# Modulated transformer layer with attention, gated MLP and sixteen-expert routed feed-forward

A Trainium2 kernel in Tile, and a series of changes to it. Each change is traced through the code, then its result is given.

The kernel runs one layer on 512 tokens: modulated projections, an attention branch and a gated MLP branch, a gated merge, an output projection into `xacc`, and a routed feed-forward of 16 experts with 64 slots each. For each expert, one-hot matmuls gather rows, `up_half` and `down` stream 24 weight blocks through a ring of SBUF slots, and for all but the last expert `put_back` and `add_rows` scatter the result into `xacc`, one expert late. The last expert is accumulated in PSUM on top of `xacc` by `preset` and `finish`, save for one half tile that `add_last` adds, then normalised and stored by `close`. Small tiles come from `sm` with six slots, PSUM tiles from `psb` with four and `ps2` with two. Tile orders the engines from the accesses to these tiles, while `need` in `runs` places each weight load behind the last `take` of the slots it overwrites.

## The inputs

The reference program's inputs, by name, type and shape:

~~~text
x: float32 [1, 512, 1024]
c: float32 [1, 1024]
ctx: float32 [1, 256, 1024]
c_ctx: float32 [1024]
w_ada: float32 [1, 1024, 6144]
b_ada: float32 [1, 6144]
norm1_g: float32 [1, 1024]
w_in: float32 [1, 1024, 5632]
b_merge_gate: float32 [1, 2048]
gmlp_ln_g: float32 [1, 1024]
gmlp_ln_b: float32 [1, 1024]
w_spatial: float32 [1, 8, 128, 128]
b_spatial: float32 [1, 8, 128]
attn_sink: float32 [1, 16]
w_proj_a: float32 [1, 1024, 1024]
w_proj_b: float32 [1, 1024, 1024]
w_out: float32 [1, 1024, 1024]
norm2_g: float32 [1, 1024]
w_router: float32 [1, 1024, 16]
w_exp_gate: float32 [1, 16, 1024, 2048]
w_exp_up: float32 [1, 16, 1024, 2048]
w_exp_down: float32 [1, 16, 2048, 1024]
final_g: float32 [1024]
~~~

## The kernel

This version passes the check below. Parts that the changes do not touch are left out, as marked.

~~~python
import numpy as np
import concourse.bass as bass
import concourse.tile as tile
from concourse import mybir
F32 = mybir.dt.float32
F32R = mybir.dt.float32r
AF = mybir.ActivationFunctionType
ALU = mybir.AluOpType
AX = mybir.AxisListType
PSUM = bass.MemoryType.PSUM
P = 128
D = 1024
T = 512
NT = 4
CT = 2
KD = 8
H = 16
G = 4
DH = 64
E = 16
CAP = 64
DE = 2048
EPS = 1e-6
NEG = -1e30
NS = 26
KEEP = 24
PARTS = (0, 9, 11, 15, 24)
SLOTS = (
# ... lines 29 to 37 left out
TAB_MASK = 0
TAB_C = 1152
TAB_S = 1408
TAB_IOTA = 1664
TAB_ID = 1728
TAB_N = 1856
C_BADA = 0
C_N1 = 16
C_C = 24
C_CCTX = 32
C_BG = 40
C_N2 = 56
C_LG = 64
C_LB = 72
C_FG = 80
C_N = 88
C_FIRST = 40
def shape_tables():
# ... lines 56 to 71 left out
    iota = np.tile(np.arange(1, CAP + 1, dtype=np.float32), (P, 1))
    return np.concatenate([mask.reshape(P, -1), cos.reshape(P, -1), sin.reshape(P, -1),
                           iota, np.eye(P, dtype=np.float32)], axis=1).astype(np.float32)
def bc_rows(ap1d, n):
    return bass.AP(tensor=ap1d.tensor, offset=ap1d.offset, ap=[[0, P], [1, n]])
def layer(tc, I, out, dbg=None):
# ... lines 78 to 80 left out
    with ExitStack() as st:
        cp = st.enter_context(tc.tile_pool(name="cp", bufs=1))
        sm = st.enter_context(tc.tile_pool(name="sm", bufs=6))
        tiny = st.enter_context(tc.tile_pool(name="tiny", bufs=12))
        psb = st.enter_context(tc.tile_pool(name="psb", bufs=4, space=PSUM))
        ps2 = st.enter_context(tc.tile_pool(name="ps2", bufs=2, space=PSUM))
# ... lines 87 to 89 left out
        slot_pools = {i: (slots if i < KEEP else st).enter_context(tc.tile_pool(name=f"slot{i}", bufs=1))
                      for i in (*range(KEEP, NS), *range(KEEP))}
        def W(dt=F32):
            return slot_pools[next(homes)].tile([P, 2048], dt, name="w")
        def S(dt=F32):
            return sm.tile([P, 512], dt, name="s")
        def V(n=4):
            t = tiny.tile([P, 16], F32, name="v")
            return t[:, :n]
        def B(dt=F32):
            return psb.tile([P, 512], dt, name="b")
        def B2():
            return ps2.tile([P, 1024], F32, name="b2")
        def split(hi, lo, raw, eng=dve):
            act.activation(hi, raw, AF.Copy)
            eng.tensor_tensor(lo, raw, hi.bitcast(F32), ALU.subtract)
        def mm3(o, sh, sl, mh, ml, first, last):
            pe.matmul(o, sh, mh, start=first, stop=False)
            pe.matmul(o, sh, ml, start=False, stop=False)
            pe.matmul(o, sl, mh, start=False, stop=last)
        tab = W()
        tab2 = cp.tile([P, TAB_N - TAB_IOTA], F32, name="tab2")
# ... lines 112 to 117 left out
        idr = cp.tile([P, P], F32R, name="idr")
        dve.tensor_copy(idr, idt)
        mhalf = cp.tile([P, 1], F32, name="mhalf")
# ... lines 121 to 123 left out
        silu_c = cp.tile([P, KD], F32, name="silu_c")
        vT = cp.tile([P, C_N], F32, name="vT")
        modT = cp.tile([P, 16, 2], F32, name="modT")
        sink = cp.tile([P, H], F32, name="sink")
# ... lines 128 to 184 left out
        def prep_tile(i):
            c, f = divmod(i, 2)
            if c >= 30 or i in tiles:
                return
            load(c)
            hl_ = W(F32R)
            rv = raws[c].rearrange("p (k c) -> p k c", k=KD)[:, :, f * P:(f + 1) * P]
            hi, lo = [hl_[:, x * D:(x + 1) * D].rearrange("p (k c) -> p k c", k=KD) for x in range(2)]
            split(hi, lo, rv)
            tiles[i] = (hi, lo)
# ... lines 195 to 204 left out
        def load_ada(h):
            for i in range(4):
                w = W()
                for j in range(2):
                    k = 2 * i + j
                    wv = w[:, j * D:(j + 1) * D].rearrange("p (m c) -> p m c", m=2)
                    src = I["w_ada"][0, k * P:(k + 1) * P, 0:2048].rearrange("p (m a c) -> a p m c", m=2, a=2)[h]
                    sp.dma_start(wv, src)
                ada[h, i] = w
# ... lines 214 to 223 left out
        def rstd_of(ss, n):
            m = V(1)
            dve.tensor_scalar(m, ss, 1.0 / n, EPS, ALU.mult, ALU.add)
            r = V(1)
            gp.tensor_tensor(r, m, mhalf, ALU.pow)
            return r
        def sum_sq(xt):
            scr = B2()
            ss = V(1)
            act.activation(scr, xt, AF.Square, accum_out=ss)
            return ss
        def scale_rows(xt, ss):
            r = rstd_of(ss, D)
            dve.tensor_scalar(xt, xt, r, None, ALU.mult)
# ... lines 238 to 244 left out
        def mod_rows(h, i):
            if i == 0:
                pms[h] = b2m[:, :512] if h else B()
            for m in range(2):
                for j in range(2):
                    o = 32 * (2 * j + m)
                    pe.matmul(pms[h][o:o + 32, :], sT[:, 2 * i + j, :], ada[h, i][:, j * D + m * 512:j * D + (m + 1) * 512],
                              start=(i == 0), stop=(i == 3))
# ... lines 253 to 269 left out
        def mod_x(h, preps=0):
            for k in range(4 * h, 4 * h + 5):
                if k < 4 * h + 4:
                    dve.tensor_scalar(hr(k), hr(k), modT[:, 8 + k, 0:1], modT[:, k, 0:1], ALU.mult, ALU.add)
                    act.activation(hh(k), hr(k), AF.Copy)
                    if k % 4 < preps:
                        prep(0, 0)
                if k > 4 * h:
                    dve.tensor_tensor(hl(k - 1), hr(k - 1), hh(k - 1).bitcast(F32), ALU.subtract)
        cr, chi, clo = W(), W(F32R), W(F32R)
        def mod_ctx(h):
            for k in range(4 * h, 4 * h + 4):
                c = slice(k * 256, (k + 1) * 256)
                dve.tensor_scalar(cr[:, c], cr[:, c], modT[:, 8 + k, 1:2], modT[:, k, 1:2], ALU.mult, ALU.add)
            c = slice(h * D, (h + 1) * D)
            split(chi[:, c], clo[:, c], cr[:, c])
# ... lines 286 to 301 left out
        KS = {}
        def stack_keys(kt, src):
            kh, kl = S(F32R), S(F32R)
            KS[kt] = (kh, kl)
            khv = kh[:, :512].rearrange("p (g x d) -> p g x d", g=G, x=2)
            klv = kl[:, :512].rearrange("p (g x d) -> p g x d", g=G, x=2)
            sb_ = src.rearrange("p (g d) -> p g d", g=G)[:, :, None, :].to_broadcast([P, G, 2, DH])
            act.activation(khv, sb_, AF.Copy, scale=0.125)
            for x in range(2):
                dve.scalar_tensor_tensor(klv[:, :, x, :], src.rearrange("p (g d) -> p g d", g=G), 0.125,
                                         khv[:, :, x, :].bitcast(F32), ALU.mult, ALU.subtract)
        def turn_keys(kt):
            for x, kk in enumerate(KS.pop(kt)):
                p = B(F32R)
                for g in range(G):
                    pe.transpose(p[:, g * P:(g + 1) * P], kk[:, g * P:(g + 1) * P], idr)
                if kt < 2:
                    d = K2[2].rearrange("p (x g j q) -> p x g j q", x=2, g=G, j=2)[:, x, :, kt, :]
                else:
                    d = K2[x].rearrange("p (g j q) -> p g j q", g=G, j=NT)[:, :, kt - 2, :]
                act.activation(d, p.bitcast(F32).rearrange("p (g q) -> p g q", g=G), AF.Copy)
        def turn_rows():
            p = B2()
            n = C_N - C_FIRST
            pe.transpose(p[:, :n], rows2, idt[:n, :n])
            dve.tensor_copy(vT[:, C_FIRST:], p[:, :n])
        def turn_ctx():
            for i in range(4):
                p = B2()[:, :512]
                for j in range(2):
                    for t in range(CT):
                        k = 2 * i + j
                        pe.transpose(p[:, (2 * j + t) * P:(2 * j + t + 1) * P],
                                     xc[:, t * D + k * P:t * D + (k + 1) * P], idt)
                if i % 2:
                    act.activation(cr[:, i * 512:(i + 1) * 512], p, AF.Copy)
                else:
                    dve.tensor_copy(cr[:, i * 512:(i + 1) * 512], p)
# ... lines 340 to 344 left out
        for t in range(NT + 1):
            if t < NT:
                x_r[t] = rstd_of(x_ss[t], D)
            if t == NT - 1:
                dve.tensor_copy(vT[:, :C_FIRST], pv[:, :C_FIRST])
            if t:
                dve.tensor_scalar(xt_(t - 1), xt_(t - 1), x_r[t - 1], None, ALU.mult)
        act.activation(silu_c, vT[:, C_C:C_C + 8], AF.Silu)
        act.activation(sT[:, :, 0:1], silu_c[:, :, None], AF.Copy)
        act.activation(sT[:, :, 1:2], vT[:, C_CCTX:C_CCTX + 8, None], AF.Silu)
        for k in range(KD):
            p = B()
# ... lines 357 to 378 left out
        def project(kt, k):
            wh, wl = split_done[k // 4]
            if kt < 2:
                c0 = k * 256 + kt * P
                a, b = chi[:, c0:c0 + P], clo[:, c0:c0 + P]
            else:
                a, b = hh(k)[:, (kt - 2) * P:(kt - 1) * P], hl(k)[:, (kt - 2) * P:(kt - 1) * P]
            mm3(kp(kt), a, b, wh[:, k % 4, :], wl[:, k % 4, :], k == 0, k == KD - 1)
# ... lines 387 to 402 left out
        todo = [0, 1, 2, 3]
        mod_cols(1, lambda: [project(0, todo.pop(0)) for _ in range(2)])
        mod_x(1)
        kps[1] = B2()
# ... lines 407 to 412 left out
        def key_tile(kt):
            act.activation(vv[:, kt], kp(kt)[:, 256:].rearrange("p (g d) -> p g d", g=G), AF.Copy)
            if kt < 2:
                stack_keys(kt, kp(kt)[:, :256])
            else:
                kr = S()
                rope(kr[:, :256], kp(kt)[:, :256], kt - 2, G)
                stack_keys(kt, kr[:, :256])
# ... lines 421 to 428 left out
        QT = {}
        def project_tiles(ci, evict, ahead):
            for t in range(NT):
                wh, wl = split_done[ci]
                p = B()
                for k in range(KD):
                    mm3(p[:, :256], hh(k)[:, t * P:(t + 1) * P], hl(k)[:, t * P:(t + 1) * P],
                        wh[:, k, :], wl[:, k, :], k == 0, k == KD - 1)
                    if k % 2:
                        if stages:
                            stages.pop(0)()
                        if k == 1:
                            ahead(t)
# ... lines 442 to 456 left out
                def parts():
                    act.activation(q2v[:, :, 0, :], qrv, AF.Copy)
                    eng.tensor_tensor(q2v[:, :, 1, :], qrv, q2v[:, :, 0, :].bitcast(F32), ALU.subtract)
                def turn():
                    pt_ = B(F32R)
                    for h in range(4):
                        pe.transpose(pt_[:, h * P:(h + 1) * P], q2[:, h * P:(h + 1) * P], idr)
                    act.activation(qv[:, :, t * P:(t + 1) * P],
                                   pt_.bitcast(F32).rearrange("p (h t) -> p h t", h=4), AF.Copy)
                return [lambda: rope(qr[:, :256], p[:, :256], t, 4, eng), parts, lambda: None, turn]
            return project_tiles(ci, evict, lambda t: prep(ci + 1, t))
        VA = []
# ... lines 469 to 472 left out
            def evict(t, p):
                d = VA[t // 2][:, (t % 2) * D + c * 256:(t % 2) * D + (c + 1) * 256]
                return [lambda: act.activation(d, p[:, :256], AF.Copy)]
            def ahead(t):
                if c < 3:
                    prep(ci + 1, t)
                elif t in (0, 2):
                    prep_tile(20 + t // 2)
            return project_tiles(ci, evict, ahead)
        yb = []
        SMX = {}
        lg_slots = [W() for _ in range(3)]
        lg_bufs = [lg_slots[i // 3][:, (i % 3) * 644:(i % 3 + 1) * 644] for i in range(8)]
        def attn_scores(g, n):
# ... lines 487 to 492 left out
            for r in range(4):
# ... lines 494 to 504 left out
                dve.tensor_tensor_reduce(s[:, :w_], p[:, 256:256 + w_], mask[:, c0:c0 + w_],
                                         -1.0, sk, ALU.add, ALU.min, mx[:, r:r + 1])
                sm_t.append(s)
                yield
        def attn_exp(g, n):
            sm_t, mx, kts = SMX[g, n]
            w_ = len(kts) * P + 1
            den = V(4)
            SMX[g, n] += (den,)
            for r in range(4):
                act.activation(sm_t[r][:, :w_], sm_t[r][:, :w_], AF.Exp, bias=mx[:, r:r + 1], scale=-1.0,
                               accum_out=den[:, r:r + 1])
                yield
# ... lines 518 to 529 left out
        def attn_out(g, blk):
            sm_t, mx, kts, den = SMX.pop((g, blk))
            if g % 2 == 0 and blk == 0:
                yb.append(W())
            y = B()
            ss = {}
            def weigh(j):
                s = ss.pop(j)
                for h in range(2):
                    pe.matmul(y[h * 64:(h + 1) * 64, :256], vv[:, kts[j], g, :], s[:, h * 256:(h + 1) * 256],
                              start=(j == 0), stop=(j == len(kts) - 1))
# ... lines 541 to 559 left out
        def filler():
            for g in range(1, G):
                yield from q_chunk(g)
            for c in range(4):
                yield from va_chunk(c)
# ... lines 565 to 597 left out
        while stages:
            stages.pop(0)()
        wsp, wst = W(), None
        wsr = wsp[:, :D].rearrange("p (g q) -> p g q", g=8)
# ... lines 602 to 613 left out
        def fold_bias():
            for a in range(2):
                p = B()
                pe.matmul(p, ones, wsT[:, a * 4:a * 4 + 4, :], start=True, stop=True)
                for g in range(a * 4, a * 4 + 4):
                    dve.scalar_tensor_tensor(bsp[:, g, :], p[:, g % 4 * P:(g % 4 + 1) * P], vT[:, C_LB + g:C_LB + g + 1],
                                             bsp[:, g, :], ALU.mult, ALU.add)
        va = lambda t: VA[t // 2][:, (t % 2) * D:(t % 2 + 1) * D]
        def ln_tile(t):
            act.activation(va(t), va(t), AF.Gelu_apprx_tanh)
            bs = V(12)
            for a in range(2):
                dve.bn_stats(bs[:, a * 6:a * 6 + 6], va(t)[:, a * 512:(a + 1) * 512])
            mv = V(2)
            dve.bn_aggr(mv, bs)
            m, r = V(1), V(1)
            dve.tensor_scalar(m, mv[:, 1:2], EPS, None, ALU.add)
            gp.tensor_tensor(r, m, mhalf, ALU.pow)
            dve.tensor_scalar(va(t), va(t), mv[:, 0:1], r, ALU.subtract, ALU.mult)
        ya_hi, ya_lo = [W(F32R), W(F32R)], [W(F32R), W(F32R)]
        us = {}
        def u_tile(g):
            wh, wl = tiles[20 + g]
            p = B()
            for k in range(KD):
                mm3(p, wh[:, k], wl[:, k], hh(k), hl(k), k == 0, k == KD - 1)
            prep_tile(22 + g)
            load((22 + g) // 2 + 1)
            us[g] = S()
            act.activation(us[g][:, :512], p, AF.Gelu_apprx_tanh)
        def mix_tile(g):
            u = us.pop(g)
            pmx = B()
            for n in range(NT):
                pe.matmul(pmx[:, n * P:(n + 1) * P], va(n)[:, g * P:(g + 1) * P], wsT[:, g, :], start=True, stop=True)
            tmp = S()
            dve.scalar_tensor_tensor(tmp[:, :512].rearrange("p (n q) -> p n q", n=NT),
                                     pmx.rearrange("p (n q) -> p n q", n=NT), vT[:, C_LG + g:C_LG + g + 1],
                                     bsp[:, g, None, :].to_broadcast([P, NT, P]), ALU.mult, ALU.add)
            dve.tensor_tensor(u[:, :512], u[:, :512], tmp[:, :512], ALU.mult)
            split(ya_hi[g // 4][:, (g % 4) * T:(g % 4 + 1) * T], ya_lo[g // 4][:, (g % 4) * T:(g % 4 + 1) * T],
                  u[:, :512])
        ln_tile(0)
# ... lines 657 to 668 left out
        sh2c, a2c, g2c = [cp.tile([P, KD], F32, name=n) for n in ("sh2c", "a2c", "g2c")]
        macc = {}
        a2x, sh2x, n2x = vT[:, 0:KD], vT[:, KD:2 * KD], vT[:, 3 * KD:4 * KD]
        sp.dma_start(n2x.rearrange("p (h j) -> p h j", h=2), I["norm2_g"][0].rearrange("(h p j) -> p h j", h=2, j=4))
        adas = {}
        def mod_load(i):
            if i >= 16:
                return
            h, k = divmod(i, KD)
            if k == 0:
                macc[h] = W()
                gp.memset(macc[h], 0.0)
                sp.dma_start(macc[h][0:1, :], I["b_ada"][0:1, 2048 + h * 2048:4096 + h * 2048])
            adas[i] = W()
            sp.dma_start(adas[i], I["w_ada"][0, k * P:(k + 1) * P, 2048 + h * 2048:4096 + h * 2048])
        def mod_step(i):
            h, k = divmod(i, KD)
            w = adas.pop(i)
            for a in range(2):
                c = slice(a * D, (a + 1) * D)
                dve.scalar_tensor_tensor(macc[h][:, c], w[:, c], silu_c[:, k:k + 1], macc[h][:, c], ALU.mult, ALU.add)
        msum = {}
        def mod_sum(h):
# ... lines 692 to 694 left out
            if h == 0:
                for a in range(2):
                    p = B()
                    c = slice(a * 512, (a + 1) * 512)
                    pe.matmul(p, ones, m[:, c], start=True, stop=True)
                    dve.tensor_copy(g1b[:, c], p)
            p = B()
            for j in range(4):
                pe.matmul(p[32 * j:32 * j + 32, :], ones[:, :32], m[:, j * 512:(j + 1) * 512], start=True, stop=True)
            msum[h] = S()
            dve.tensor_copy(msum[h], p)
        def mod_turn(h):
            by_4 = lambda v: v.rearrange("p (j q) -> p j q", q=4)
            def turned(cols):
                p = B()
                for q in range(4):
                    pe.transpose(p[:, q * P:(q + 1) * P], msum[h][:, cols(q)], idt)
                return p.rearrange("p (q j c) -> p j q c", q=4, j=4)[:, :, :, 0]
            pv = turned(lambda q: slice(q * P, (q + 1) * P))
            px = turned(lambda q: slice(q, 512, 4))
            if h == 0:
                dve.tensor_copy(by_4(sh2c), pv[:, 2:])
                dve.tensor_copy(by_4(sh2x), px[:, 2:])
            else:
                dve.scalar_tensor_tensor(by_4(a2x), px[:, :2], 1.0, by_4(n2x), ALU.add, ALU.mult)
                dve.scalar_tensor_tensor(by_4(a2c), pv[:, :2], 1.0, by_4(vT[:, C_N2:C_N2 + KD]), ALU.add, ALU.mult)
                dve.tensor_copy(by_4(g2c), pv[:, 2:])
                wt = S()[:, :KD * E].rearrange("p (k e) -> p k e", k=KD)
                dve.tensor_tensor(wt, wr, sh2c[:, :, None].to_broadcast([P, KD, E]), ALU.mult)
                dve.tensor_tensor(wr, wr, a2c[:, :, None].to_broadcast([P, KD, E]), ALU.mult)
                dve.tensor_reduce(part, wt.rearrange("p k e -> p e k"), axis=AX.X, op=ALU.add)
        pos = cp.tile([P, NT, E], F32, name="pos")
        part = pos[:, 1]
        def shift_logits():
            ones = S()[:, :P]
            gp.memset(ones, 1.0)
            p = B()
            pe.matmul(p[:, :E], ones, part, start=True, stop=True)
            dve.tensor_copy(lc, p[:, :E])
        mA = [W(), W()]
# ... lines 735 to 739 left out
        wr = cp.tile([P, KD, E], F32, name="wr")
        lc = cp.tile([P, E], F32, name="lc")
        sp.dma_start(wr, I["w_router"][0].rearrange("(k p) e -> p k e", p=P))
        mod_load(0)
        for side in range(2):
            yh, yl = (yah, yal) if side == 0 else (ybh, ybl)
            for c in range(4):
                i0 = 28 + side * 16 + 4 * c
                if side == 1 and c % 2 == 0:
                    mg_hi.append(W(F32R))
                    mg_lo.append(W(F32R))
                zs = []
                for u_ in range(4):
                    f = 2 * c + u_ % 2
                    wh, wl = tiles[i0 + u_]
                    p = B()
                    ah, al = (hh, hl) if u_ < 2 else (yh, yl)
                    for k in range(KD):
                        mm3(p, wh[:, k], wl[:, k], ah(k), al(k), k == 0, k == KD - 1)
                    prep_tile(i0 + u_ + 2)
                    load((i0 + u_ + 2) // 2 + 1)
                    if side == 0:
                        mod_load(c * 4 + u_ + 1)
                    if side == 1 and c == 0 and u_ == 0:
                        yb_hi, yb_lo = [W(F32R), W(F32R)], [W(F32R), W(F32R)]
                        for i in range(2):
                            split(yb_hi[i], yb_lo[i], yb[i])
                    if u_ < 2:
                        z = S()
                        zs.append(z)
                        act.activation(z, p, AF.Sigmoid, bias=vT[:, C_BG + side * 8 + f:C_BG + side * 8 + f + 1])
                    else:
                        z = zs[u_ - 2]
# ... lines 773 to 775 left out
                        else:
                            dve.tensor_tensor(z, p, z, ALU.mult)
                            dve.tensor_tensor(z, m, z, ALU.add)
                            split(mg_hi[f // 4][:, (f % 4) * T:(f % 4 + 1) * T],
                                  mg_lo[f // 4][:, (f % 4) * T:(f % 4 + 1) * T], z)
                    if side == 0:
                        mod_step(c * 4 + u_)
                    if (side, c, u_) in ((0, 2, 1), (1, 0, 1)):
                        mod_sum(side)
                    if (side, c, u_) in ((0, 2, 2), (1, 0, 2)):
                        mod_turn(side)
                    if (side, c, u_) == (1, 2, 1):
                        shift_logits()
                    if side == 1 and c == 3 and u_ in (1, 2):
                        for q in range(4):
                            prep(29 + u_, q)
        blocks = []
        for e in range(E):
            for w in ("w_exp_gate", "w_exp_up"):
                for q in range(2):
                    blocks.append((I[w][0, e, q * 512:(q + 1) * 512].rearrange("(p j) c -> p (j c)", j=4), 4))
            for q in range(2):
                blocks.append((I["w_exp_down"][0, e, q * D:(q + 1) * D].rearrange("(p j) d -> p (j d)", j=8), 4))
        NP = E * 24
        GATE, ROWS = 15, 0
        later = [i for i in range(KEEP) if i != GATE]
        home = list(range(KEEP)) + later
        while len(home) < NP:
            home += later[2:]
        parts = {}
        def slot(i, n=1):
            a = max(p for p in PARTS if p <= i)
            return parts[a][:, (i - a) * 2048:(i - a + n) * 2048]
        def longest(t):
            if t < KEEP:
                return 4
            if t < 48 or t >= NP - 12:
                return 1
            return 2 if t < 96 else 4
        runs = []
        t, before = 0, {}
        for src, m in blocks:
            a = 0
            while a < m:
                n = 1
                while a + n < m and n < longest(t) and home[t + n] == home[t] + n and home[t + n] not in PARTS:
                    n += 1
                need = max(before.get(home[t + x], -1) for x in range(n)) + 1
                runs.append((t, n, src[:, a * 2048:(a + n) * 2048], need))
                for x in range(n):
                    before[home[t + x]] = t + x
                a, t = a + n, t + n
        runs = iter(runs)
        coming = [next(runs)]
        def load_runs(wanted):
            while coming and wanted(coming[0]):
                t, n, src, _ = coming.pop()
                sp.dma_start(slot(home[t], n), src)
                coming.extend([r for r in [next(runs, None)] if r])
        def open_ring():
            slots.close()
            for a, b in zip(PARTS, PARTS[1:]):
                pool = st.enter_context(tc.tile_pool(name=f"part{a}", bufs=1, reuse_waits="tile"))
                parts[a] = pool.tile([P, (b - a) * 2048], F32, name="part")
            load_runs(lambda r: r[0] < KEEP)
        mgh = lambda k: mg_hi[k // 4][:, (k % 4) * T:(k % 4 + 1) * T]
        mgl = lambda k: mg_lo[k // 4][:, (k % 4) * T:(k % 4 + 1) * T]
        acc = [W(), W()]
        xacc = lambda t: acc[t // 2][:, (t % 2) * D:(t % 2 + 1) * D]
        for t in range(NT):
            sp.dma_start(xacc(t), I["x"][0, t * P:(t + 1) * P, :])
        load(32)
        load(33)
        xnw = []
        xn = lambda t: xnw[t // 2][:, (t % 2) * D:(t % 2 + 1) * D]
        rstd2 = cp.tile([P, NT], F32, name="rstd2")
        aff = cp.tile([P, NT, E], F32, name="aff")
        def out_cols(t, c0, n, hooks):
            p = B()[:, :n]
            for k in range(KD):
                wh, wl = split_done[30 + c0 // 512 * 2 + k // 4]
                c = slice(c0 % 512, c0 % 512 + n)
                mm3(p, mgh(k)[:, t * P:(t + 1) * P], mgl(k)[:, t * P:(t + 1) * P], wh[:, k % 4, c], wl[:, k % 4, c],
                    k == 0, k == KD - 1)
                if k + 1 in hooks:
                    hooks[k + 1]()
            return p
        def add_cols(t, c0, n, p):
            c = slice(c0, c0 + n)
            u = S()[:, :n]
            dve.tensor_tensor(u, p, g1b[:, c], ALU.mult)
            dve.tensor_tensor(xacc(t)[:, c], xacc(t)[:, c], u, ALU.add)
            scr = S()
            s1 = V(1)
            act.activation(scr[:, :n], xacc(t)[:, c], AF.Square, accum_out=s1)
            return s1
        def add_squares(t, c0, n, s1):
            m = V(1)
            if t in MS:
                dve.scalar_tensor_tensor(m, s1, 1.0 / D, MS[t], ALU.mult, ALU.add)
            else:
                dve.tensor_scalar(m, s1, 1.0 / D, EPS, ALU.mult, ALU.add)
            MS[t] = m
            if c0 + n == D:
                gp.tensor_tensor(rstd2[:, t:t + 1], m, mhalf, ALU.pow)
        MS = {}
        XT = {}
        lgb = [B2(), B2()]
        lg = lambda t: lgb[t // 2][:, (t % 2) * 512:(t % 2) * 512 + E]
        def turn_cols(t, c0, n, eng):
            p = B()
            for k in range(n // P):
                pe.transpose(p[:, k * P:(k + 1) * P], xacc(t)[:, c0 + k * P:c0 + (k + 1) * P], idt)
            XT[t, c0] = S()
            if eng is act:
                act.activation(XT[t, c0][:, :n], p[:, :n], AF.Copy)
            else:
                dve.tensor_copy(XT[t, c0][:, :n], p[:, :n])
        strips = {}
        fold = pos[:, 0]
        dve.tensor_reduce(fold, idt.rearrange("p (j c) -> p c j", j=4)[:, :E], axis=AX.X, op=ALU.add)
        def logit_cols(t, c0, n):
            x = XT.pop((t, c0))
            if n == 512:
                p = B()
                w = wr.rearrange("p k e -> p (k e)")
                for k in range(4):
                    pe.matmul(p[32 * k:32 * k + 32, :P], w[:, k * E:k * E + 32], x[:, k * P:(k + 1) * P],
                              start=True, stop=True)
                dve.tensor_copy(x[:, :P], p[:, :P])
                strips[t] = x
# ... lines 907 to 910 left out
        def add_strips(t):
            pe.matmul(lg(t), strips.pop(t)[:, :P], fold, start=True, stop=False)
        cur = [S(), S()]
        def soft_exp(t):
            l = V(E)
            dve.scalar_tensor_tensor(l, lg(t), rstd2[:, t:t + 1], lc, ALU.mult, ALU.add)
            nm = V(1)
            dve.tensor_reduce(nm, l, axis=AX.X, op=ALU.max, negate=True)
            ex, sm_ = V(E), V(1)
            act.activation(ex, l, AF.Exp, bias=nm, accum_out=sm_)
            return ex, sm_
        def soft_end(t, ex, sm_):
            rs = V(1)
            dve.reciprocal(rs, sm_)
            dve.tensor_scalar(aff[:, t, :], ex, rs, None, ALU.mult)
        def turn_aff(ts):
            p = B()
            for t in ts:
                pe.transpose(p[:E, t * P:(t + 1) * P], aff[:, t, :], idt)
            c = slice(ts[0] * P, (ts[-1] + 1) * P)
            if len(ts) > 1:
                act.activation(cur[0][:E, c], p[:E, c], AF.Copy)
            else:
                dve.tensor_copy(cur[0][:E, c], p[:E, c])
        def keep_warm(after, n=3):
            w = B()
            pe.matmul(w[:8, :8], after[:E, :8], one_t[:, :8], start=True, stop=True)
            w = B()
            for _ in range(n):
                pe.matmul(w, idr, idr[:, None, :].to_broadcast([P, 4, P]), start=True, stop=True)
        one_t = S()[:E]
        gp.memset(one_t, 1.0)
        act.activation(V(1), mhalf, AF.Exp)
        units = [(t, c0, n) for c0, n in ((0, 512), (512, 256), (768, 256)) for t in range(NT)]
        for i, (t, c0, n) in enumerate(units):
# ... lines 946 to 949 left out
            p = out_cols(t, c0, n, hooks)
            soft = soft_exp(t - 1) if c0 == 768 and t else None
            s1 = add_cols(t, c0, n, p)
            if soft:
# ... lines 954 to 975 left out
        for a in range(2):
            c = slice(a * 256, (a + 1) * 256)
            dve.tensor_tensor_scan(cs[:E, c], one_t[:, c], sel[:E, c], cs[:E, 255:256] if a else 0.0, ALU.mult, ALU.add)
            if a == 0:
                keep_warm(cs, 2)
# ... lines 981 to 985 left out
        XE = {}
        def one_hot(e, scale=None):
            oh = S()[:, :512].rearrange("p (t s) -> p t s", t=NT)
            for t in range(NT):
                o = oh[:, t].rearrange("p (h s) -> p h s", h=2)
                if scale is None:
                    dve.tensor_scalar(o, iota, pos[:, t, e:e + 1], None, ALU.is_equal)
                else:
                    dve.tensor_scalar(o, iota, pos[:, t, e:e + 1], scale[:, t:t + 1], ALU.is_equal, ALU.mult)
            return oh
        def to_modulated(e, p, ks, c0=0):
            for k in ks:
                j, h = k % 4, k // 4
                dve.tensor_scalar(XE[e][0][:, j, h], p[:, j * P - c0 + h * CAP:j * P - c0 + (h + 1) * CAP],
                                  a2x[:, k:k + 1], sh2x[:, k:k + 1], ALU.mult, ALU.add)
        def by_feature():
            return S()[:, :512].rearrange("p (j h s) -> p j h s", j=4, h=2)
        def gather_first():
            oh = one_hot(0, rstd2)
            ps, xe = [B(), B()], S()
            XE[0] = by_feature(), None
            def part(a, t):
                for h in range(2):
                    x = xacc(t)[:, h * 512:(h + 1) * 512].rearrange("p (c b j) -> p b c j", b=2, j=2)[:, a]
                    pe.matmul(ps[a][h * 64:(h + 1) * 64, :256], oh[:, t, :64], x,
                              start=(t == 0), stop=(t == NT - 1))
            for a, t in ((0, 0), (1, 0), (0, 1), (1, 1), (0, 2), (0, 3)):
                part(a, t)
            dve.tensor_copy(xe[:, :P], ps[0][:, :P])
            act.activation(xe[:, P:256], ps[0][:, P:256], AF.Copy)
            part(1, 2)
            part(1, 3)
            act.activation(xe[:, 256:512], ps[1][:, :256], AF.Copy)
            pt = [B(), B()]
            for j in range(4):
                c = slice(j // 2 * 256 + j % 2, (j // 2 + 1) * 256, 2)
                pe.transpose(pt[j // 2][:, j % 2 * P:(j % 2 + 1) * P], xe[:, c], idt)
            for ks in ((0, 1), (2, 3), (4, 5), (6, 7)):
                a = ks[0] // 2 % 2
                to_modulated(0, pt[a], ks, a * 256)
        OH = {}
        def pick(e):
            OH[e] = (one_hot(e, None if xnw else rstd2), xn if xnw else xacc)
        def gather(e):
            oh, rows_ = OH.pop(e)
            p = B()
            for t in range(NT):
                for h in range(2):
                    pe.matmul(p[h * 64:(h + 1) * 64, :], oh[:, t, :64], rows_(t)[:, h * 512:(h + 1) * 512],
                              start=(t == 0), stop=(t == NT - 1))
            XE[e] = xe = S()
            dve.tensor_copy(xe[:, :P], p[:, :P])
            act.activation(xe[:, P:512], p[:, P:], AF.Copy)
        def gather_turn(e):
            xe = XE[e]
            p = B()
            for j in range(4):
                pe.transpose(p[:, j * P:(j + 1) * P], xe[:, j::4], idt)
            XE[e] = by_feature(), None
            to_modulated(e, p, range(KD))
        def gather_rest(e):
            ohv = one_hot(e, aff[:, :, e])
            pt_ = B()
            for t in range(NT):
                pe.transpose(pt_[:, t * P:(t + 1) * P], ohv[:, t], idt)
            oht = S()
            act.activation(oht[:, :512], pt_, AF.Copy)
            XE[e] = (XE[e][0], oht)
        g2w = []
        def diag_rows(cols, a, w):
            ones = S()[:, :w]
            gp.memset(ones, 1.0)
            dg = S()
            gp.tensor_tensor(dg.rearrange("p (k c) -> p k c", k=4), idt[:, None, :].to_broadcast([P, 4, P]),
                             cols[:, a * 4:a * 4 + 4, None].to_broadcast([P, 4, P]), ALU.mult)
            return ones, dg
        def spread(o, cols):
            for a in range(2):
                ones, dg = diag_rows(cols, a, P)
                p = B()
                pe.matmul(p, ones, dg, start=True, stop=True)
                dve.tensor_copy(o[:, a * 512:(a + 1) * 512], p)
        def spread_halves(o, cols):
            p = B()
            for a in range(2):
                ones, dg = diag_rows(cols, a, 64)
                pe.matmul(p[a * 64:(a + 1) * 64, :], ones, dg, start=True, stop=True)
            dve.tensor_copy(o, p)
        def settle_gate():
            spread_halves(g2w[0][:, :512], g2c)
        def settle_rows():
            xnw.extend([slot(ROWS), slot(ROWS + 1)])
            for t in range(NT):
                act.activation(xn(t), xacc(t), AF.Copy, scale=rstd2[:, t:t + 1])
        def take(i):
            if i == 3 * KD + 2:
                settle_rows()
            load_runs(lambda r: r[3] <= i)
            return slot(home[i])
        HT = {}
        def up_half(e, before):
            xt = XE[e][0]
            pp_ = []
            for m in range(2):
                p = B2()
                pp_.append(p)
                for k in range(KD):
                    w = take(e * 24 + m * 8 + k)
                    x = xt[:, k % 4, k // 4, :]
                    wv = w.rearrange("p (h c n j) -> p h n c j", h=2, n=2, j=4)
                    for n in range(2):
                        for h in range(2):
                            pe.matmul(p[h * 64:(h + 1) * 64, n * 512:(n + 1) * 512], x, wv[:, h, n],
                                      start=(k == 0), stop=(k == KD - 1))
                    if e == E - 1 and m == 1 and k in (2, 4):
                        for c in range(2):
                            preset(k // 2 - 1, c)
                    if m == 1 and k == 4 and e + 1 < E:
                        pick(e + 1)
                    if before and m == 0 and k in (3, 6):
                        add_rows(*before, (0, 1) if k == 3 else (2, 3))
            hs = []
            for n in range(2):
                s = S()
                act.activation(s[:, :512], pp_[0][:, n * 512:(n + 1) * 512], AF.Silu)
                dve.tensor_tensor(s[:, :512], s[:, :512], pp_[1][:, n * 512:(n + 1) * 512], ALU.mult)
                hs.append(s)
            HT[e] = hs
        def turn_hidden(e):
            hT = []
            both = B2() if e == E - 1 else None
            for n in range(2):
                p = B() if both is None else both[:, n * 512:(n + 1) * 512]
                for j in range(4):
                    pe.transpose(p[:, j * P:(j + 1) * P], HT[e][n][:, j:512:4], idt)
                s = g2w[0][:, D + n * 512:D + (n + 1) * 512]
                if n:
                    act.activation(s, p, AF.Copy)
                else:
                    dve.tensor_copy(s, p)
                hT.append(s.rearrange("p (j h s) -> p j h s", j=4, h=2))
            HT[e] = hT
        def down(e, between):
            hT = HT[e]
            if e == E - 1:
                yb2 = B2()
                y = yb2[:, :512]
                LAST[3, 1], LAST[3, 0] = y, yb2[:, 512:]
            else:
                y = B()
            for i in range(KD):
                w = take(e * 24 + 16 + i)
                for j in range(2):
                    (h, n), r = divmod(i // 2, 2), i % 2 * 2 + j
                    for c in range(2):
                        pe.matmul(y[c * 64:(c + 1) * 64, :], hT[n][:, r, h, :],
                                  w[:, j * D + c * 512:j * D + (c + 1) * 512],
                                  start=(i == 0 and j == 0), stop=(i == KD - 1 and j == 1))
                between(i)
            if e == E - 1:
                preset(3, 0)
            yw = S()[:, :512]
            dve.tensor_tensor(yw, y, g2w[0][:, :512], ALU.mult)
            return yw
        LAST, two = {}, []
        def preset(t, c):
            if (t, c) not in LAST:
                LAST[t, c] = B()
            pe.matmul(LAST[t, c], idt, xacc(t)[:, c * 512:(c + 1) * 512], start=True, stop=False)
        def put_back(e, yw, ts):
            ps = {}
            for t in ts:
                for c in range(2):
                    ps[t, c] = B()
                    r = slice(c * 64, (c + 1) * 64)
                    pe.matmul(ps[t, c], XE[e][1][r, t * P:(t + 1) * P], yw[r, :], start=True, stop=True)
            return ps
        def add_rows(e, yw, ts):
            ps = put_back(e, yw, ts)
            for (t, c), p in ps.items():
                x = xacc(t)[:, c * 512:(c + 1) * 512]
                dve.tensor_tensor(x, x, p, ALU.add)
        gather_first()
        pend = None
        for e in range(E):
            if e == E - 1:
                fg = xnw[0][:, :D]
                spread(fg, vT[:, C_FG:C_FG + KD])
            up_half(e, pend)
            if e + 1 < E:
                gather(e + 1)
            if e == 0:
                g2w.append(slot(GATE))
            turn_hidden(e)
            if e + 1 < E:
                gather_turn(e + 1)
            def ahead(i):
                if i == 1 and e == 0:
                    gather_rest(0)
                if i == 2 and e == 0:
                    settle_gate()
                if i == 4 and e + 1 < E:
                    gather_rest(e + 1)
                if i == 1 and e == E - 1:
                    two.append(B2())
                    for c in range(2):
                        LAST[2, c] = two[0][:, c * 512:(c + 1) * 512]
                        preset(2, c)
            pend = (e, down(e, ahead))
        e, yw = pend
        scr = S()
        sq, fr = {}, {}
        cols = lambda t, c: xacc(t)[:, c * 512:(c + 1) * 512]
        def finish(t, c):
            r = slice(c * 64, (c + 1) * 64)
            alone = (t, c) == (3, 1)
            pe.matmul(LAST[t, c], XE[e][1][r, t * P:(t + 1) * P], yw[r, :], start=alone, stop=True)
        def add_last():
            dve.tensor_tensor(cols(3, 1), cols(3, 1), LAST[3, 1], ALU.add)
            LAST[3, 1] = cols(3, 1)
        def squares(t):
            for c in ((0, 1) if t != 2 else (0,)):
                s1 = sq[t, c] = V(1)
                p, o = (LAST[t, c], scr[:, :512]) if t != 2 else (two[0], xacc(t))
                act.activation(o, p, AF.Square, scale=1.0 / 32, accum_out=s1)
            m = V(1)
            if t != 2:
                dve.scalar_tensor_tensor(m, sq[t, 0], EPS, sq[t, 1], ALU.add, ALU.add)
            else:
                dve.tensor_scalar(m, sq[t, 0], EPS, None, ALU.add)
            fr[t] = V(1)
            gp.tensor_tensor(fr[t], m, mhalf, ALU.pow)
        def close(t):
            for c in range(2):
                dve.scalar_tensor_tensor(cols(t, c), LAST[t, c], fr[t], fg[:, c * 512:(c + 1) * 512], ALU.mult, ALU.mult)
            sp.dma_start(out[0, t * P:(t + 1) * P, :], xacc(t))
        for t in (0, 1, 3, 2):
# ... lines 1223 to 1233 left out
_INS = ["x", "c", "ctx", "c_ctx", "w_ada", "b_ada", "norm1_g", "w_in", "b_merge_gate", "gmlp_ln_g", "gmlp_ln_b",
        "w_spatial", "b_spatial", "attn_sink", "w_proj_a", "w_proj_b", "w_out", "norm2_g", "w_router",
        "w_exp_gate", "w_exp_up", "w_exp_down", "final_g"]
def kernel(**inputs):
# ... lines 1238 to 1241 left out
    for name in _INS + ["tab"]:
        a = shape_tables() if name == "tab" else np.ascontiguousarray(inputs[name])
        arrays[f"in_{name}_dram"] = a
        aps[name] = nc.dram_tensor(f"in_{name}_dram", a.shape, mybir.dt.from_np(a.dtype), kind="ExternalInput").ap()
    o = nc.dram_tensor("out_0_dram", (1, T, D), F32, kind="ExternalOutput").ap()
# ... lines 1247 to 1251 left out
~~~

## The check

Each version is built for the chip and then run in the instruction-level simulator with its race detector on. The run must end, and the outputs must be finite and agree with the reference within bounds. A version can fail by a data race (a PSUM bank conflict among them), a semaphore race, a deadlock, NaN or inf, wrong values, a read of memory that it has not written, or a refusal by the build. The simulator fills memory that was never written with NaN and refuses most reads of bytes that still belong to an earlier tile. Tile gives a tile its slot at its first write; tiles of one tag take their slots in the order in which the code first writes them, while other ready work may be reordered; a deadlock over slots is found when the kernel is built.

## Change 1, to the kernel above

~~~diff
--- before.py
+++ after.py
@@ -1164,7 +1164,7 @@
             ps = put_back(e, yw, ts)
             for (t, c), p in ps.items():
                 x = xacc(t)[:, c * 512:(c + 1) * 512]
-                dve.tensor_tensor(x, x, p, ALU.add)
+                dve.scalar_tensor_tensor(x, p, aff[:, t, e:e + 1], x, ALU.mult, ALU.add)
         gather_first()
         pend = None
         for e in range(E):
~~~

`add_rows` now multiplies each `put_back` product `p` by the column `aff[:, t, e:e+1]` while adding it to the rows of `xacc(t)`. Two things are to be checked: whether each expert's weight from `aff` enters the sum in `xacc` exactly once along `gather_rest`, `put_back` and `add_rows`, and whether `aff[:, t, e:e+1]` matches the tokens on the partitions of `p`.

`gather_rest(e)` builds `ohv = one_hot(e, aff[:, :, e])`. With a scale, `one_hot` applies `ALU.is_equal, ALU.mult`, so a nonzero entry is the token's `aff` value and not 1. Four transposes and an `AF.Copy` carry the entries into `oht`, stored as `XE[e][1]`. `put_back` contracts `XE[e][1][r, t * P:(t + 1) * P]` with `yw[r, :]` over the 64 slots in `r`, so `p` already contains the weight once. The changed line multiplies by `aff[:, t, e:e + 1]` again, and `xacc` receives the weight squared. `up_half(1)` to `up_half(15)` call `add_rows` for `pend`, so this hits experts 0 to 14. Expert 15 goes through `finish` and has its weight once.

Row q of `p` is column `t * P + q` of `oht`, the transpose of partition q of `ohv[:, t]`. `soft_end(t)` writes `aff[:, t, :]` for the same tokens, so the column is aligned. The tokens are right, but softmax weights below 1 are squared, so fifteen experts add rows to `xacc` that are too small, and the output is wrong.

Verdict: it gives wrong values.

Result: the version gave wrong values.

~~~text
output 0 (1, 512, 1024): relative error 1.584e-01 (under 2e-2 is asked for); farthest at (0, 511, 256): -1.6151336431503296 for -4.792661190032959
~~~

## Change 2, to the kernel above

~~~diff
--- before.py
+++ after.py
@@ -809,9 +809,9 @@
         def longest(t):
             if t < KEEP:
                 return 4
-            if t < 48 or t >= NP - 12:
+            if t < 48 or t >= NP - 4:
                 return 1
-            return 2 if t < 96 else 4
+            return 2 if t < 96 or t >= NP - 8 else 4
         runs = []
         t, before = 0, {}
         for src, m in blocks:
@@ -1027,7 +1027,7 @@
         def pick(e):
             OH[e] = (one_hot(e, None if xnw else rstd2), xn if xnw else xacc)
         def gather(e):
-            oh, rows_ = OH.pop(e)
+            oh, rows_ = OH[e]
             p = B()
             for t in range(NT):
                 for h in range(2):
@@ -1044,11 +1044,13 @@
             XE[e] = by_feature(), None
             to_modulated(e, p, range(KD))
         def gather_rest(e):
-            ohv = one_hot(e, aff[:, :, e])
+            oh, rows_ = OH.pop(e, (None, None))
+            last = e == E - 1
+            ohv = one_hot(e, aff[:, :, e] if last else None) if last or rows_ is not xn else oh
             pt_ = B()
             for t in range(NT):
                 pe.transpose(pt_[:, t * P:(t + 1) * P], ohv[:, t], idt)
-            oht = S()
+            oht = S(F32 if last else F32R)
             act.activation(oht[:, :512], pt_, AF.Copy)
             XE[e] = (XE[e][0], oht)
         g2w = []
@@ -1100,6 +1102,8 @@
                     if e == E - 1 and m == 1 and k in (2, 4):
                         for c in range(2):
                             preset(k // 2 - 1, c)
+                    if m == 1 and k == 0 and e == E - 1:
+                        spread(fg, vT[:, C_FG:C_FG + KD])
                     if m == 1 and k == 4 and e + 1 < E:
                         pick(e + 1)
                     if before and m == 0 and k in (3, 6):
@@ -1146,7 +1150,11 @@
                 preset(3, 0)
             yw = S()[:, :512]
             dve.tensor_tensor(yw, y, g2w[0][:, :512], ALU.mult)
-            return yw
+            if e == E - 1:
+                return yw
+            yh, yl = S(F32R)[:, :512], S(F32R)[:, :512]
+            split(yh, yl, yw)
+            return yh, yl
         LAST, two = {}, []
         def preset(t, c):
             if (t, c) not in LAST:
@@ -1157,20 +1165,21 @@
             for t in ts:
                 for c in range(2):
                     ps[t, c] = B()
-                    r = slice(c * 64, (c + 1) * 64)
-                    pe.matmul(ps[t, c], XE[e][1][r, t * P:(t + 1) * P], yw[r, :], start=True, stop=True)
+                for x in range(2):
+                    for c in range(2):
+                        r = slice(c * 64, (c + 1) * 64)
+                        pe.matmul(ps[t, c], XE[e][1][r, t * P:(t + 1) * P], yw[x][r, :], start=(x == 0), stop=(x == 1))
             return ps
         def add_rows(e, yw, ts):
             ps = put_back(e, yw, ts)
             for (t, c), p in ps.items():
                 x = xacc(t)[:, c * 512:(c + 1) * 512]
-                dve.tensor_tensor(x, x, p, ALU.add)
+                dve.scalar_tensor_tensor(x, p, aff[:, t, e:e + 1], x, ALU.mult, ALU.add)
         gather_first()
         pend = None
         for e in range(E):
             if e == E - 1:
                 fg = xnw[0][:, :D]
-                spread(fg, vT[:, C_FG:C_FG + KD])
             up_half(e, pend)
             if e + 1 < E:
                 gather(e + 1)
~~~

For all experts but the last, the `aff` factor moves into `add_rows`, `yw` is split into two F32R parts, and one-hots stored with `xn` are reused; the `fg` spread moves into `up_half`, and late weight runs lengthen. Two things are to be checked: whether the live `S` tiles always fit the six slots of `sm`, and whether every expert, the last included, gets its `aff` weight exactly once.

`yw`, `yh` and `yl` are the last `S` tiles that `down(e)` writes. Beside them live `XE[e][1]`, `XE[e + 1][0]` and `XE[e + 1][1]`: six tiles on six slots, since the reused one-hot is last read by the transposes of `gather_rest(e + 1)` at `i == 4`. `split` is the last reader of `yw`, so `up_half(15)` starts with five. Its first own `S` tiles are those of `spread` at `m == 1`, `k == 0`, behind both `add_rows` calls, which release `XE[14][1]`, `yh` and `yl`. Two tiles plus two `ones`/`dg` pairs make six.

For experts 0 to 14 `ohv` holds only 0 and 1: stored where `rows_` is `xn` (2 to 14), rebuilt for 0 and 1. `put_back` sums both parts of `yw`, and `add_rows` applies `aff` once. Expert 15 has `aff` in `ohv` and goes through `finish`, which adds no factor.

`fg` is filled behind `gather(15)`, the last reader of `xn`. The runs at 372, 376 and 378 have `need` 354, 357 and 359, ahead of their takes.

Verdict: it passes the check.

Result: the version passed the check.

## Change 3, to the kernel above

~~~diff
--- before.py
+++ after.py
@@ -809,9 +809,9 @@
         def longest(t):
             if t < KEEP:
                 return 4
-            if t < 48 or t >= NP - 12:
+            if t < 48 or t >= NP - 4:
                 return 1
-            return 2 if t < 96 else 4
+            return 2 if t < 96 or t >= NP - 8 else 4
         runs = []
         t, before = 0, {}
         for src, m in blocks:
~~~

`longest` now allows runs of four up to block `NP - 8`, runs of two for the next four blocks, and single blocks for the last four. Two things are to be checked: whether each merged run's `need` covers the last `take` of every slot it overwrites, and whether each run stays on consecutive `home` slots of one `parts` tile and is issued before its first `take`.

`NP` is 384, and from block 47 on `home` repeats the 21 entries of `later[2:]`, so a slot's earlier user is 21 blocks back. Only runs that start at 372 or later differ. Blocks 372 to 374 go to slots 12, 13 and 14 as one run; their earlier users are 351, 352 and 353, and `need` takes the maximum plus one, 354. Pair 376, 377 overwrites blocks 355 and 356 with `need` 357; pair 378, 379 overwrites 357 and 358 with `need` 359. `load_runs` holds a run until `r[3] <= i`, so every earlier block's matmuls stand in front of the load.

`home[375]` is 16, since slot 15 is `GATE`, so the test `home[t + n] == home[t] + n` ends the run at slot 14. Slots 12 to 14 lie in the tile of part 11, slots 17 to 20 in that of part 15. The first takes are at 372, 376 and 378, eighteen or nineteen takes behind the loads. The single blocks 380 to 383 have `need` 360 to 363. Each weight block reaches its slot in time and overwrites nothing unread.

Verdict: it passes the check.

Result: the version passed the check.

## Change 4, on top of change 2

~~~diff
--- before.py
+++ after.py
@@ -809,9 +809,9 @@
         def longest(t):
             if t < KEEP:
                 return 4
-            if t < 48 or t >= NP - 4:
+            if t < 48 or t >= NP - 12:
                 return 1
-            return 2 if t < 96 or t >= NP - 8 else 4
+            return 2 if t < 96 else 4
         runs = []
         t, before = 0, {}
         for src, m in blocks:
~~~

`longest` returns to single-block loads for the last twelve blocks, with everything else of the earlier version kept. Two things are to be checked: whether `load_runs` issues each of these shorter runs before the `take` that reads its slot, and whether the rest of the version, `spread` inside `up_half` included, is right without the longer runs at the end.

Blocks 372 to 383 become twelve runs of one. From block 47 on `home` cycles through 21 slots, so their earlier users are blocks 351 to 362 and their `need` values are 352 to 363. `load_runs` takes the runs in order, and these values rise with the block, so each load is issued 20 takes ahead of its own `take`, and behind the matmuls of the block it overwrites.

`take(i)` returns `slot(home[i])` whatever the run length was, so the matmuls read the same bytes. `spread` in `up_half` writes `xnw[0][:, :D]`, slot 0, which `later[2:]` leaves out; no weight load lands there after block 24. At `m == 1`, `k == 0` the calls of `add_rows` at `k == 3` and `k == 6` have released `XE[14][1]`, `yh` and `yl`. `XE[15][0]` and `XE[15][1]` remain, and two `ones`/`dg` pairs bring `sm` to six of six. At the end of each earlier `down(e)` the count is also six: `XE[e][1]`, `XE[e + 1][0]`, `XE[e + 1][1]`, `yw`, `yh`, `yl`. None of these counts involves a weight run.

Verdict: it passes the check.

Result: the version passed the check.

## Change 5, on top of change 2

~~~diff
--- before.py
+++ after.py
@@ -1180,6 +1180,7 @@
         for e in range(E):
             if e == E - 1:
                 fg = xnw[0][:, :D]
+                spread(fg, vT[:, C_FG:C_FG + KD])
             up_half(e, pend)
             if e + 1 < E:
                 gather(e + 1)
~~~

A call of `spread` into `fg` is added before the last expert's `up_half`, and the call inside `up_half` stays. Two things are to be checked: whether `ones` and `dg` can get slots of `sm` at the added call, given the `S` tiles whose last readers come later, and whether both calls write the same values to `fg` after the last read of `xn` rows there.

`down(14)` returns `yh, yl`, and its `yw` ends with `split`. When the added call comes, five `S` tiles are live: `XE[14][1]`, `yh`, `yl`, `XE[15][0]` and `XE[15][1]`. `diag_rows` first writes `ones` with `gp.memset`, which takes the sixth slot. `dg`, written by the `gp.tensor_tensor` behind it, is the seventh tile and waits.

`ones` is released by `pe.matmul(p, ones, dg, ...)`, which needs `dg`. `XE[14][1]`, `yh` and `yl` are released by `add_rows(14)`; its `ps[t, c] = B()` tiles come behind `p` of `spread` in their tag, and `p` is first written by that same matmul. `XE[15][1]` is read by `finish`, which needs `yw` of expert 15, an `S` tile behind `dg`. `XE[15][0]` has its 64 readers in `up_half(15)`, all of which the code puts on `pe` behind the call. Six of six slots stay held and `dg` gets none.

Both calls would write the same values from `vT[:, C_FG:C_FG + KD]`, behind `gather(15)`, the last reader of `xn`. The contents of `fg` are not at fault; the build stops at the first `dg`.

Verdict: it deadlocks.

Result: the version deadlocked.

~~~text
DeadlockException: Deadlock detected!
Tile s_8701 (needed by I-8702, InstTensorTensor from kernel.py::1061) is waiting for a slot of tag 's' (without tag= or offset=, a tile's tag is its name) of pool 'sm' (bufs=6); all of that tag's slots are held by s_8468, s_8635, s_8677, s_8695, s_8696, s_8699.
If the tiles on a line above must be live at the same time, raise bufs= for their tag or give some of them another tag.
  line 1257, in kernel: with tile.TileContext(nc) as tc:
~~~

## Change 6, on top of change 2

~~~diff
--- before.py
+++ after.py
@@ -1027,7 +1027,7 @@
         def pick(e):
             OH[e] = (one_hot(e, None if xnw else rstd2), xn if xnw else xacc)
         def gather(e):
-            oh, rows_ = OH[e]
+            oh, rows_ = OH.pop(e)
             p = B()
             for t in range(NT):
                 for h in range(2):
~~~

`gather` again removes its entry from `OH`, so the later `OH.pop` in `gather_rest` takes its default of `(None, None)`. Two things are to be checked: whether `gather_rest` then builds for every expert the one-hot that `put_back` and `add_rows` expect, and whether the additional `one_hot` tile fits the six slots of `sm` beside the `S` tiles live during `down`.

`gather(e)` runs in the iteration before expert e's own, ahead of the `gather_rest(e)` that `down(e - 1)` calls at `i == 4`. With the entry removed, `OH.pop(e, (None, None))` gives `rows_` as `None`, so `rows_ is not xn` is true for every expert. Experts 0 to 14 get `one_hot(e, None)`, entries of 0 and 1 built from `pos[:, t, e:e + 1]`; these copy exactly into the F32R `oht`, and `add_rows` applies `aff[:, t, e:e + 1]` once. Expert 15 takes `aff[:, :, e]` as scale into an F32 `oht`, and `finish` adds no factor.

At `i == 4` of `down(e)` the picked one-hot has ended with the matmuls of `gather(e + 1)`. Live are `XE[e][1]` and `XE[e + 1][0]`; the new `ohv` and `oht` make four of six. The transposes release `ohv`. At the end `XE[e][1]`, `XE[e + 1][0]`, `XE[e + 1][1]`, `yw`, `yh` and `yl` make six. For expert 0, `gather_rest(0)` at `i == 1` finds `XE[1][0]` beside its two tiles. Every tile gets a slot, and every weight enters once.

Verdict: it passes the check.

Result: the version passed the check.

## Change 7, on top of change 3

~~~diff
--- before.py
+++ after.py
@@ -1044,7 +1044,9 @@
             XE[e] = by_feature(), None
             to_modulated(e, p, range(KD))
         def gather_rest(e):
-            ohv = one_hot(e, aff[:, :, e])
+            oh, rows_ = OH.pop(e, (None, None))
+            last = e == E - 1
+            ohv = one_hot(e, aff[:, :, e] if last else None) if last or rows_ is not xn else oh
             pt_ = B()
             for t in range(NT):
                 pe.transpose(pt_[:, t * P:(t + 1) * P], ohv[:, t], idt)
~~~

`gather_rest` now pops `OH` with a default and uses `aff` as the one-hot's scale for the last expert only, otherwise taking an unscaled or stored one-hot. Two things are to be checked: whether every expert's `aff` weight still reaches `xacc` through `put_back` and `add_rows`, and whether `ohv` selects the right tokens given what `gather` leaves in `OH`.

`yw` is `y` times `g2w[0][:, :512]`, `put_back` multiplies it by `XE[e][1]`, and `add_rows` is `dve.tensor_tensor(x, x, p, ALU.add)`. None of these three contains `aff`; the scale of `one_hot` in `gather_rest` was its way into the sum. The new line passes `aff[:, :, e] if last else None`, so for experts 0 to 14 the entries of `ohv` are 0 and 1. Their rows enter `xacc` with weight 1 in place of the softmax value. Expert 15 keeps its scale and passes through `finish` with its weight once.

`gather(e)` still does `OH.pop(e)`, and it runs ahead of `gather_rest(e)`; for expert 0 no entry was ever made. `rows_` is therefore `None` each time, and for experts 0 to 14 `one_hot(e, None)` is built anew from `pos[:, t, e:e + 1]`. It marks the right tokens in the right slots, so the selection holds.

Fifteen of sixteen experts lose their weight. Every token they serve has unweighted expert rows added to its row of `xacc`, and the normalised output is wrong.

Verdict: it gives wrong values.

Result: the version gave wrong values.

~~~text
output 0 (1, 512, 1024): relative error 4.607e-01 (under 2e-2 is asked for); farthest at (0, 359, 256): 5.498654842376709 for -0.6619870662689209
~~~

## Change 8, on top of change 2

~~~diff
--- before.py
+++ after.py
@@ -1102,8 +1102,6 @@
                     if e == E - 1 and m == 1 and k in (2, 4):
                         for c in range(2):
                             preset(k // 2 - 1, c)
-                    if m == 1 and k == 0 and e == E - 1:
-                        spread(fg, vT[:, C_FG:C_FG + KD])
                     if m == 1 and k == 4 and e + 1 < E:
                         pick(e + 1)
                     if before and m == 0 and k in (3, 6):
~~~

The call of `spread` into `fg` inside the last expert's `up_half` is removed, while the assignment of `fg` to `xnw[0][:, :D]` stays. Two things are to be checked: whether `fg` holds the values of `vT[:, C_FG:C_FG + KD]` when `close` reads it, and whether the `S` and `B` tiles around `preset` still get their slots in order.

`fg = xnw[0][:, :D]` names bytes and writes nothing. `xnw[0]` is `slot(ROWS)`, slot 0, and `settle_rows` filled its first 1024 columns with `xn(0)`: the rows of `xacc(0)` times `rstd2[:, 0:1]`, taken at block 26. `later[2:]` leaves slot 0 out of the ring, so those rows stay. The version it starts from replaced them by the call of `spread` in `up_half(15)`, which this diff removes. `close(t)` multiplies `LAST[t, c]` and `fr[t]` by `fg[:, c * 512:(c + 1) * 512]`, so partition q of every tile is scaled by the normalised row of token q. For `t == 0` a token is multiplied by its own normalised row instead of by the gain from `vT[:, C_FG:C_FG + KD]`.

Without the call, two `ones`/`dg` pairs and two `B` tiles fall away. The four `preset` tiles at `k == 2` and `k == 4` follow those of `add_rows(14)`, which its `dve` adds release, so slots come in order.

The bytes were written, so the values are finite, but all four output tiles carry the wrong factor.

Verdict: it gives wrong values.

Result: the version gave wrong values.

~~~text
output 0 (1, 512, 1024): relative error 1.935e+00 (under 2e-2 is asked for); farthest at (0, 121, 94): 57.78923797607422 for -5.756639003753662
~~~
